# A change to a kernel

A Trainium2 kernel in raw Bass. Each change is traced through the code before it is run; then its result is given, and at the end why.

## The inputs

From the reference program:

~~~python
D_MODEL = 1024
BATCH = 1
SEQ = 256
DEPTH = 2
GRID_W = 64
CTX_LEN = 256
MLA_HEADS = 8
MLA_NOPE = 64
MLA_ROPE = 32
MLA_V = 64
MLA_Q_LORA = 256
MLA_KV_LORA = 128
MLA_SCALE = (MLA_NOPE + MLA_ROPE) ** -0.5
NA_HEADS = 4
NA_HEAD_DIM = 64
NA_WIN_R = 8
NA_WIN_C = 16
NA_COL_BLOCK = 16
NA_KEY_COLS = 32
NA_SCALE = NA_HEAD_DIM ** -0.5
FT_GROUPS = 4
FT_GROUP_DIM = 64
N_EXPERTS = 16
N_GROUPS = 4
EXPERTS_PER_GROUP = N_EXPERTS // N_GROUPS
TOP_K = 2
EXPERT_FF = 256
ROPE_THETA = 10000.0
NORM_EPS = 1e-6
Q_BLOCK = 128
NEG_INF = -1e30
N_BRANCH = 3
MLA_WIDTH = MLA_HEADS * MLA_V
NA_WIDTH = NA_HEADS * NA_HEAD_DIM
FT_WIDTH = FT_GROUPS * FT_GROUP_DIM
IN_SPLITS = (MLA_Q_LORA, MLA_KV_LORA, MLA_ROPE, NA_WIDTH, NA_WIDTH, NA_WIDTH, FT_WIDTH)
IN_WIDTH = sum(IN_SPLITS)
kernel_name = 'hybrid_mla_natten_fnet_groupmoe_block'
_drawn_inputs = setup_inputs
def setup_inputs(seed: int = 0) -> dict:
    key = jax.random.key(seed)
    ks = jax.random.split(key, 32)
    cnt = [0]
    def nrm(shape, scale):
        k = ks[cnt[0]]
        cnt[0] += 1
        return jax.random.normal(k, shape, jnp.float32) * scale
    D = D_MODEL
    L = DEPTH
    return {
        'x': nrm((BATCH, SEQ, D), 1.0),
        'c': nrm((BATCH, D), 1.0),
        'ctx': nrm((BATCH, CTX_LEN, D), 1.0),
        'c_ctx': nrm((D,), 1.0),
        'w_ada': nrm((L, D, 6 * D), 0.5 * D ** -0.5),
        'b_ada': nrm((L, 6 * D), 0.02),
        'norm1_g': 1.0 + nrm((L, D), 0.05),
        'norm2_g': 1.0 + nrm((L, D), 0.05),
        'w_in': nrm((L, D, IN_WIDTH), D ** -0.5),
        'q_norm_g': 1.0 + nrm((L, MLA_Q_LORA), 0.05),
        'w_q_up': nrm((L, MLA_Q_LORA, MLA_HEADS * (MLA_NOPE + MLA_ROPE)), MLA_Q_LORA ** -0.5),
        'kv_norm_g': 1.0 + nrm((L, MLA_KV_LORA), 0.05),
        'w_kv_up': nrm((L, MLA_KV_LORA, MLA_HEADS * (MLA_NOPE + MLA_V)), MLA_KV_LORA ** -0.5),
        'na_rpb': nrm((L, NA_HEADS, 2 * NA_WIN_R - 1, 2 * NA_WIN_C - 1), 0.1),
        'w_gate': nrm((L, D, N_BRANCH * D), D ** -0.5),
        'b_gate': nrm((L, N_BRANCH * D), 0.02),
        'w_br_mla': nrm((L, MLA_WIDTH, D), MLA_WIDTH ** -0.5),
        'w_br_na': nrm((L, NA_WIDTH, D), NA_WIDTH ** -0.5),
        'w_br_ft': nrm((L, FT_WIDTH, D), FT_WIDTH ** -0.5),
        'w_out': nrm((L, D, D), D ** -0.5),
        'router_w': nrm((D, N_EXPERTS), D ** -0.5),
        'router_bias': nrm((N_EXPERTS,), 0.01),
        'w_e_gate': nrm((L, N_EXPERTS, D, EXPERT_FF), D ** -0.5),
        'w_e_up': nrm((L, N_EXPERTS, D, EXPERT_FF), D ** -0.5),
        'w_e_down': nrm((L, N_EXPERTS, EXPERT_FF, D), EXPERT_FF ** -0.5),
        'final_norm_g': 1.0 + nrm((D,), 0.05),
    }
def setup_inputs(seed=0):
    import zlib
    import numpy as np
    out = dict(_drawn_inputs(seed))
    spreads = {}
    factors = {'q_norm_g': 6.754, 'kv_norm_g': 8.0, 'na_rpb': 8.0, 'b_gate': 5.925}
    for name, (base, spread) in spreads.items():
        noise = np.random.default_rng([zlib.crc32(name.encode()), seed]).standard_normal(out[name].shape)
        drawn = base * np.exp(spread * noise) if base else spread * noise
        out[name] = jnp.asarray(drawn.astype(out[name].dtype))
    for name, factor in factors.items():
        out[name] = (out[name] * factor).astype(out[name].dtype)
    return out
~~~

## The kernel

This version passes the check below. Parts that the changes do not touch are left out, as marked.

~~~python
from contextlib import ExitStack
import concourse.bass as bass
from concourse import mybir
import numpy as np
F32 = mybir.dt.float32
F32R = mybir.dt.float32r
ALU = mybir.AluOpType
ACT = mybir.ActivationFunctionType
AX = mybir.AxisListType.X
P = 128
D = 1024
KB = D // P
S_LAT = 256
S_CTX = 256
T = S_LAT + S_CTX
DEPTH = 2
# ... lines 17 to 29 left out
MOD = 6 * KB
CH = 2048
# ... lines 32 to 37 left out
RAW = 5
HALF = CH // 2
# ... lines 40 to 49 left out
def build(nc, wts, xin, vecs, rope, dft, biases, out):
    ctx = ExitStack()
    with ctx:
        base = nc.sbuf_base + (-nc.sbuf_base) % 64
        at = [base]
        def place(name, shape, dt, off=None):
            size = 4 * int(np.prod(shape[1:]))
            o = at[0] if off is None else off
            if off is None:
                at[0] += size + (-size) % 32
            return nc.alloc_sbuf_tensor_at(name, shape, dt, offset=o)
        x = place("x", [P, KB, T], F32)
        h_at = at[0]
        h_hi = place("h_hi", [P, KB, T], F32R)
        h_lo = place("h_lo", [P, KB, T], F32R)
        xc = nc.alloc_sbuf_tensor_at("xc", [P, KB, T], F32, offset=h_at)
        raw = place("raw", [P, RAW, CH], F32)
        raw_at = at[0] - 4 * RAW * CH
        lo = place("lo", [P, RAW, CH], F32R, raw_at)
# ... lines 69 to 78 left out
        mod = place("mod", [P, DEPTH, MOD, 2], F32)
        coef = place("coef", [P, DEPTH, 2, KB, 2], F32)
# ... lines 81 to 85 left out
        before = place("before", [P, P], F32)
# ... lines 87 to 90 left out
        A0 = at[0]
        K1 = 1024
# ... lines 93 to 118 left out
        xtok = place("xtok", [P, 4, D], F32, A0)
        htok_hi = place("htok_hi", [P, 4, D], F32R, A0 + 16 * K1)
        htok_lo = place("htok_lo", [P, 4, D], F32R, A0 + 32 * K1)
        hu = place("hu", [P, 5, D], F32, A0 + 4 * K1)
        yring = place("yring", [P, 2, D], F32, A0 + 24 * K1)
        yt = place("yt", [P, 4, D], F32, A0 + 4 * K1)
# ... lines 125 to 132 stand in the diff
        zeros = place("zeros", [P, D], F32, A0 + 64 * K1)
        rt = place("rt", [P, 14, 4, N_EXP], F32, R0)
        shw = place("shw", [P, 2, KB, N_EXP], F32, R0)
        pairs6 = place("pairs6", [P, 4, 4, 8], F32, R0 + 2 * 256)
        wins = place("wins", [P, 4, 4, 8], F32, R0 + 4 * 256)
        shift = place("shift", [P, 2, N_EXP], F32, R0 + 14 * 256)
# ... lines 139 to 166 left out
        gates_by_slot = nc.dram_tensor("gates_by_slot", [7 * P, 4], F32).ap()
        y_by_slot = [nc.dram_tensor(f"y_by_slot{l}", [(6 - 2 * l) * P + 1, D], F32).ap() for l in range(DEPTH)]
        shift_by_stream = nc.dram_tensor("shift_by_stream", [2, D], F32).ap()
        bank = [ctx.enter_context(nc.psum_tensor(f"bank{i}", [P, 512], F32)) for i in range(8)]
        def sem(name):
# ... lines 172 to 178 stand in the diff
        x_in = [sem(f"x_in{a}") for a in range(4)]
        ada_used = sem("ada_used")
        ada_rows = sem("ada_rows")
        ada_turned = sem("ada_turned")
        ada_mod = sem("ada_mod")
        cst_in = [sem(f"cst_in{l}") for l in range(DEPTH)]
        nab_in = [sem(f"nab_in{l}") for l in range(DEPTH)]
# ... lines 186 to 211 left out
        gxhi_done = sem("gxhi_done")
# ... lines 213 to 253 left out
        w_used = sem("w_used")
# ... lines 255 to 262 left out
        def results(n, banks=None, chunk=False):
            got = []
# ... lines 265 to 275 left out
        def items(l):
            got = []
# ... lines 278 to 290 left out
        plan = []
        for l in range(DEPTH):
# ... lines 293 to 331 left out
            n_unit = 4 + n_ext
            shares = [(0, 1), (4,), (5,), (2, 3), (6,)] if l == 0 else [(0, 1), (2,), (3,), (4,)]
            n_step = 4 * len(shares)
# ... lines 335 to 343 left out
            s["gu"] = [results(2, [0, 1] if i else [4, 5], chunk=True) if len(shares[i // 4]) == 2
                       else results(1, [i % 2], chunk=True) for i in range(n_step)]
            s["hdT"] = [results(1, [2])[0] for i in range(n_step)]
            s["Y"] = {}
            for p, units in enumerate(shares):
                for a, u_ in enumerate(units):
                    s["Y"][u_] = results(2, [4 + 2 * a, 5 + 2 * a] if len(units) == 2 else
# ... lines 351 to 353 left out
            plan.append(s)
# ... lines 355 to 359 left out
        ada = [at_ for pair in pairs for at_ in pair]
# ... lines 361 to 366 left out
        first = {}
        home = []
        stream = [("ada", 0), ("ada", 1), ("mix", 0), ("ada", 2), ("ada", 3), ("ada", 4), ("ada", 5), ("mix", 1),
                  ("ada", 6), ("ada", 7)]
        ring_slot = [0, 1, 2, 3, 4, 0, 1, 3, 4, 0]
        n_split = 0
        n_dram = DEPTH * N_ADA
        for l in range(DEPTH):
            n_step = plan[l]["n_step"]
            first["in", l] = n_split
            first["moe", l] = n_split + N_MIX
            home += [n_dram + i for i in range(N_MIX)]
            e0 = n_dram + N_MIX
            for i in range(n_step):
                at_ = [(l, i // 4, e0 + 3 * (i % 4) + a) for a in range(3)]
                home += at_[:2]
                if i > 0:
                    home.append(down_at)
                down_at = at_[2]
            home.append(down_at)
            n_end = n_split + N_MIX + 3 * n_step
            stream += [("mix", s) for s in range(n_split + (2 if l == 0 else 0), n_split + N_IN + N_UP)]
            late = [("mix", s) for s in range(n_split + N_IN + N_UP, n_end)]
            if l > 0:
                kept = len(stream)
                stream.append(late.pop(0))
            stream += [("ada", 2 * pair_at[l, i] + a) for i in range(len(plan[l]["items"])) if (l, i) in pair_at
                       for a in range(2)]
            stream += late
            n_split = n_end
            n_dram += N_MIX + 3 * N_EXP
        at_ada = {n: p for p, (kind, n) in enumerate(stream) if kind == "ada"}
        at_mix = {n: p for p, (kind, n) in enumerate(stream) if kind == "mix"}
# ... lines 400 to 409 stand in the diff
                step += 1
        ring_turn, ring_prev, last_in = [], [], {}
        for p, slot_ in enumerate(ring_slot):
            ring_prev.append(last_in.get(slot_))
            ring_turn.append(ring_slot[:p].count(slot_))
            last_in[slot_] = p
        def in_halves(p):
            kind, n = stream[p]
            return kind == "mix" and any(first["moe", l] <= n < first["moe", l] + 3 * plan[l]["n_step"] for l in range(DEPTH))
        def raw_wait(p, a):
# ... lines 420 to 428 stand in the diff
            return 6 + g % 2 if g < n_early else 7
        def group_rows(g):
            return rows0[:, g % 2, :] if g < n_early else rows[:, g % 2, :]
        def up_chunk(l, i):
            return first["moe", l] + (3 * i - 1 if i else 0)
        def down_chunk(l, i):
            return first["moe", l] + min(3 * i + 4, 3 * plan[l]["n_step"] - 1)
        def step_halves(l, i):
            got = []
            if i < plan[l]["n_step"]:
                got += range(2 * up_chunk(l, i), 2 * up_chunk(l, i) + 4)
            if i > 0:
                got += range(2 * down_chunk(l, i - 1), 2 * down_chunk(l, i - 1) + 2)
            return got
        def units_of(l, i):
            return plan[l]["shares"][i // 4]
        def parts(l, i):
            return (0, 1) if len(units_of(l, i)) == 2 else (i % 2,)
        def halves_before(l, i):
            return sum(len(units_of(a, b)) for a in range(l + 1) for b in range(plan[a]["n_step"] if a < l else i))
        def turned_at(l, i):
            if i in (2, 3):
                return {a: 4 * (i - 2) + a for a in range(4)}
            if 4 <= i < 12:
# ... lines 453 to 464 stand in the diff
                        kind, n = stream[ring_prev[p]]
                        if kind == "ada":
                            sp.wait_ge(ada_used, n + 1)
                        else:
                            sp.wait_ge(w_used, 2 * n + (a + 1 if in_halves(p) else 2))
                    sp.dma_start(raw_of(p)[:, o:o1], src[:, o:o1]).then_inc(raw_full[ring_slot[p]][a], 16)
            for a in range(4):
                sp.dma_start(x[:, 2 * a:2 * a + 2, :], xin[:, 2 * a:2 * a + 2, :]).then_inc(x_in[a], 16)
            groups = {}
            for p, (kind, n) in enumerate(stream):
                if (kind, n) == ("mix", first["in", 1] + 2):
                    sp.wait_ge(yt_in, 64)
                if kind == "ada":
                    l, c = ada[n]
                    load(p, wts[l * N_ADA + c])
                elif isinstance(home[n], int):
                    load(p, wts[home[n]])
                else:
                    l, u, c = home[n]
                    if (l, u) not in groups:
                        if u < 2:
                            sp.wait_ge(gx_done, 2 * l + u + 1)
                        r = plan[l]["code"][u]
                        groups[l, u] = sp.value_load(group_of_step[0:1, r:r + 1], min_val=0, max_val=N_GRP - 1)
                    load(p, wts[bass.ds(groups[l, u] * 12 + c, 1)].rearrange("o p n -> (o p) n"))
            for a in range(4):
                sp.wait_ge(y_done, 2 * a + 2)
                sp.dma_start(out[:, 2 * a:2 * a + 2, :], x[:, 2 * a:2 * a + 2, 0:S_LAT]).then_inc(y_out, 16)
            sp.wait_ge(y_out, 64)
        @block.gpsimd
        def _(pool):
# ... lines 496 to 518 left out
            for l in range(DEPTH):
# ... lines 520 to 530 left out
                nt, ns = (4, 2) if l == 0 else (2, 1)
                L = plan[l]
                n_unit = L["n_unit"]
                if l == 0:
# ... lines 535 to 537 left out
                    for u_ in range(2, n_unit):
                        pool.dma_start(by_slot[u_ * P:(u_ + 1) * P, :], zeros[:]).then_inc(zeros_put, 16)
# ... lines 540 to 553 left out
                if l == 0:
# ... lines 555 to 557 left out
                    pool.wait_ge(zeros_put, 16 * (n_unit + 1))
# ... lines 559 to 576 left out
                for u_ in L["order"][:-1]:
                    for b, was in L["Y"][u_]:
                        pool.wait_ge(free[b], was + 1)
                    pool.dma_start(y_by_slot[l][u_ * P:(u_ + 1) * P, :], yring[:, u_ % 2, :]).then_inc(y_put[u_ % 2], 16)
                for a in range(2):
                    pool.wait_ge(y_put[a], 16 * (3 * l + (n_unit - 1) // 2))
# ... lines 583 to 586 left out
        def _(act):
            n_sq = [0]
            n_norm = [0]
            def half_high(g):
# ... lines 591 to 593 left out
                if g >= N_HI:
                    act.wait_ge(w_used, g - N_HI + 1)
                nc.scalar.copy(w_hi[:, g % N_HI, :], raw_of(c)[:, o:o + HALF]).then_inc(hi_done, 1)
# ... lines 597 to 599 left out
            def chunk_done(s):
                act.wait_ge(w_used, 2 * s + 2)
# ... lines 602 to 629 left out
            def mod_rows(g):
# ... lines 631 to 633 left out
                nc.scalar.copy(group_rows(g), bank[group_bank(g)][:]).then_inc(ada_rows, 1)
            def copies(l, nt):
                n0 = l * KB
                for kb in range(KB):
# ... lines 638 to 647 left out
                    for st in range(nt // S_LAT):
                        c = slice(st * S_LAT, (st + 1) * S_LAT)
                        ins = nc.scalar.activation(h_hi[:, kb, c], tmp[:, kb % 2, c], ACT.Identity,
                                                   bias=mod[:, l, kb, st:st + 1])
# ... lines 652 to 669 left out
            for l in range(DEPTH):
# ... lines 671 to 679 left out
                for i, (b, was) in enumerate(L["qlat"]):
                    nc.scalar.copy(lat[:, i, 0:nq], bank[b][:, 0:nq]).then_inc(lat_done, 1)
# ... lines 682 to 685 left out
                nc.scalar.copy(lat[:, 2, :], bank[b][:]).then_inc(lat_done, 1)
# ... lines 687 to 694 left out
                for i, (b, was) in enumerate(L["naq"]):
                    nc.scalar.activation(naq[:, i, 0:nq], bank[b][:, 0:nq], ACT.Identity, scale=NA_SCALE).then_inc(free[b], 1)
# ... lines 697 to 699 left out
                def lat_high(i):
                    n = nq if i < 2 else T
                    act.wait_ge(latn_done, 3 * l + i + 1)
                    nc.scalar.copy(lat_hi[:, i, 0:n], lat[:, i, 0:n]).then_inc(lathi_done, 1)
# ... lines 704 to 709 left out
                for i, (b, was) in enumerate(L["nak"]):
                    nc.scalar.copy(nak[:, i, :], bank[b][:]).then_inc(free[b], 1)
                high(s0 + 6)
                chunk_done(s0 + 5)
                for i in range(0, nq // P, 2):
                    b, was = L["navu"][i]
                    nc.scalar.copy(u[:, i, :], bank[b][:, CW:2 * CW]).then_inc(ua_done, 1)
                high(s0 + 7)
                for i in (0, 2):
                    b, was = L["navu"][i]
                    nc.scalar.copy(nav[:, i, :], bank[b][:, 0:CW]).then_inc(free[b], 1)
                def spectrum(g):
                    b, was = L["ftp"][g]
                    act.wait_ge(full[b], nth(b, was))
                    nc.scalar.copy(fpq[g % 2][:], bank[b][:]).then_inc(free[b], 1)
                def fourier_high(g):
# ... lines 726 to 728 left out
                    nc.scalar.copy(o_sp[:, 6 + g % 2, 0, t0:t0 + S_LAT], bank[b][:, 0:S_LAT]).then_inc(ohi_done, 1)
                def keys(i):
# ... lines 731 to 733 left out
                    nc.scalar.copy(k[0:64, 2 * i + 1, :], bank[b][64:128, :]).then_inc(free[b], 1)
# ... lines 735 to 744 left out
                for i in (0, 2):
                    b, was = L["vup"][i]
                    act.wait_ge(full[b], nth(b, was))
                    nc.scalar.copy(v[:, i, :], bank[b][:]).then_inc(free[b], 1)
# ... lines 749 to 751 left out
                def softmax(i):
                    kind, h, q0, k0, nk = its[i]
                    for qb in range(2):
                        b, was = L["S"][i][qb]
                        act.wait_ge(max_done, 2 * (n0 + i) + qb + 1)
                        nc.scalar.activation(prob[:, i % 2, qb, 0:nk * P], bank[b][:, 0:nk * P], ACT.Exp,
                                             bias=smx[:, i % 2, 2 + qb:3 + qb], scale=1.0,
# ... lines 759 to 764 left out
                def out_high(i):
                    kind, h, q0, k0, nk = its[i]
# ... lines 767 to 769 left out
                    nc.scalar.copy(o_sp[:, ob, 0, q0:q0 + S_LAT], bank[b][:, 0:S_LAT]).then_inc(ohi_done, 1)
# ... lines 771 to 790 left out
                for j in range(N_MERGE):
                    M = L["merge"][j]
                    for a in range(3):
# ... lines 794 to 796 left out
                        for c in range(2):
# ... lines 798 to 801 left out
                            nc.scalar.activation(g3[:, a, c, 0:nq], bank[b][:, 0:nq], ACT.Sigmoid,
                                                 bias=vec[:, col:col + 1]).then_inc(free[b], 1)
                    for c in range(2):
                        half_high(2 * s + 4 + c)
                        act.wait_ge(m_done, 2 * (N_MERGE * l + j) + c + 1)
                        nc.scalar.copy(m_hi[:, 2 * j + c, 0:nq], g3[:, 0, c, 0:nq]).then_inc(mhi_done, 1)
                    s += 1
                preload(ACT.Sqrt)
                nt, ns = nq // P, nq // S_LAT
                for j in range(N_OUT):
# ... lines 812 to 818 left out
                    if ns == 2 and j >= 2:
# ... lines 820 to 822 left out
                        nc.scalar.copy(sh4[0:4, (j - 2) * 512:(j - 1) * 512], bank[b][0:4, :]).then_inc(free[b], 1)
# ... lines 824 to 830 left out
                nc.scalar.copy(lrow[:, 0:nq], bank[b][:, 0:nq]).then_inc(lrow_done, 1)
# ... lines 832 to 834 left out
                nc.scalar.activation(rs[:, 0:nt], bank[L["norm2"][0][0]][:, 0:nt], ACT.Sqrt, bias=eps[:, 0:1],
# ... lines 836 to 843 left out
                for t in range(nt):
                    nc.scalar.activation(htok_hi[:, t, :], xtok[:, t, :], ACT.Identity, scale=rs[:, t:t + 1])\
                      .then_inc(htok_done, 1)
                preload(ACT.Silu)
                n_step, n_unit = L["n_step"], L["n_unit"]
                def slot_rows():
                    b, was = L["ind"][0]
                    act.wait_ge(full[b], nth(b, was))
                    nc.scalar.copy(in_slot[0:4, :], bank[b][0:4, 0:2 * P]).then_inc(free[b], 1)
                if ns == 2:
                    slot_rows()
                half_high(2 * s)
                for r in range(KB // 2):
                    b, was = L["gs"][r]
                    act.wait_ge(full[b], nth(b, was))
                    if ns == 2:
                        ins = nc.scalar.copy(h_hi[:, 2 * r:2 * r + 2, 0:2 * P], bank[b][:].rearrange("p (k n) -> p k n", k=2))
                    else:
                        for kb in (2 * r, 2 * r + 1):
                            ins = nc.scalar.activation(h_hi[:, kb, 0:2 * P], bank[b][:, kb % 2 * 2 * P:kb % 2 * 2 * P + 2 * P],
                                                       ACT.Identity, bias=mod[:, l, 24 + kb, 0:1])
# ... lines 865 to 868 left out
                half_high(2 * s + 3)
                i0 = 0 if l == 0 else plan[0]["n_step"]
                last = n_unit - 1
                def more(g):
                    if g + N_HI < N_HALF:
                        half_high(g + N_HI)
# ... lines 875 to 884 stand in the diff
                    for r, (b, was) in zip(parts(l, i), L["gu"][i]):
                        nc.scalar.activation(s_act[:, r, :], bank[b][:, 0:FF], ACT.Silu).then_inc(silu_done, 1)
                def hidden_high(i):
                    b, was = L["hdT"][i]
                    n = FF * len(L["gu"][i])
                    act.wait_ge(full[b], nth(b, was))
                    nc.scalar.copy(hdT_hi[:, i % 2, 0:n], bank[b][:, 0:n]).then_inc(hdhi_done, 1)
                def rows_out(p):
                    chunk_done(down_chunk(l, 4 * p + 3))
                    for u_ in L["shares"][p]:
                        b, was = L["Y"][u_][0]
                        if u_ >= 2:
                            act.wait_ge(y_put[u_ % 2], 16 * (3 * l + L["order"].index(u_) // 2))
                        nc.scalar.copy(yring[:, u_ % 2, 0:512], bank[b][:]).then_inc(free[b], 1)
                def rows_high():
                    chunk_done(down_chunk(l, n_step - 1))
                    for c, (b, was) in enumerate(L["Y"][last]):
                        nc.scalar.copy(yl_hi[:, c * 512:(c + 1) * 512], bank[b][:]).then_inc(yhi_done, 1)
                for i in range(n_step + 1):
                    hs = step_halves(l, i)
                    blocks = turned_at(l, i)
                    if i == n_step:
# ... lines 907 to 924 left out
                    if i == 0:
                        b, was = L["row"][0]
                        act.wait_ge(full[b], nth(b, was))
                        nc.scalar.copy(sbr[:, 0:nq], bank[b][:, 0:nq]).then_inc(free[b], 1)
# ... lines 929 to 932 left out
                n_after = T if l + 1 < DEPTH else S_LAT
# ... lines 934 to 941 left out
        def _(dve):
# ... lines 943 to 947 left out
            def half_low(g):
# ... lines 949 to 951 left out
                nc.vector.tensor_tensor(lo_of(c)[:, o:o + HALF], raw_of(c)[:, o:o + HALF],
                                        w_hi[:, g % N_HI, :].bitcast(F32), ALU.subtract).then_inc(lo_done, 1)
# ... lines 954 to 956 left out
            def chunk_done(s):
                dve.wait_ge(w_used, 2 * s + 2)
# ... lines 959 to 1059 left out
            for l in range(DEPTH):
# ... lines 1061 to 1085 left out
                def lat_low(i):
                    n = nq if i < 2 else T
                    dve.wait_ge(lathi_done, 3 * l + i + 1)
                    nc.vector.tensor_tensor(lat_lo[i][:, 0:n], lat[:, i, 0:n], lat_hi[:, i, 0:n].bitcast(F32),
                                            ALU.subtract).then_inc(latlo_done, 1)
# ... lines 1091 to 1126 left out
                def keys(i):
# ... lines 1128 to 1130 left out
                    else:
                        dve.wait_ge(w_used, 2 * s0 + 15)
# ... lines 1133 to 1152 left out
                def maxima(i):
                    kind, h, q0, k0, nk = its[i]
# ... lines 1155 to 1165 left out
                def normalise(i):
                    kind, h, q0, k0, nk = its[i]
# ... lines 1168 to 1173 left out
                def out_low(i):
                    kind, h, q0, k0, nk = its[i]
# ... lines 1176 to 1206 left out
                for j in range(N_MERGE):
                    M = L["merge"][j]
# ... lines 1209 to 1211 left out
                    def gated(a, c):
                        bg, wasg = M["gate"][2 * a + c]
                        dve.wait_ge(free[bg], wasg + 1)
# ... lines 1215 to 1229 left out
                    dve.wait_ge(w_used, 2 * s + 1)
# ... lines 1231 to 1246 left out
                nt, ns = nq // P, nq // S_LAT
# ... lines 1248 to 1313 left out
                nc.vector.tensor_tensor(by_stream, by_stream, shift[:, 0:ns, :].rearrange("p s (o e) -> p s o e", o=1)
                                        .to_broadcast([P, ns, nt // ns, N_EXP]), ALU.add).then_inc(z_done, 1)
# ... lines 1316 to 1408 left out
                n_unit, n_step = L["n_unit"], L["n_step"]
                last = n_unit - 1
# ... lines 1411 to 1417 left out
                else:
                    stt(group_of_step[:, 1:4], past_of[:, 0:3], 1.0, ahead[:, 1:4], ALU.mult, ALU.subtract).then_inc(gx_done, 1)
                t0 = 0 if l == 0 else 4
                for t in range(nt):
                    dve.wait_ge(htok_done, t0 + t + 1)
                    nc.vector.scalar_tensor_tensor(out=htok_lo[:, t, :], in0=xtok[:, t, :], scalar=rs[:, t:t + 1],
# ... lines 1424 to 1433 stand in the diff
                    dve.wait_ge(gshi_done, KB // 2 * l + r + 1)
                    if ns == 2:
                        ins = nc.vector.tensor_tensor(h_lo[:, 2 * r:2 * r + 2, 0:2 * P], bank[b][:].rearrange("p (k n) -> p k n", k=2),
                                                      h_hi[:, 2 * r:2 * r + 2, 0:2 * P].bitcast(F32), ALU.subtract)
                    else:
                        for kb in (2 * r, 2 * r + 1):
                            ins = stt(h_lo[:, kb, 0:2 * P], bank[b][:, kb % 2 * 2 * P:kb % 2 * 2 * P + 2 * P], mod[:, l, 24 + kb, 0:1],
                                      h_hi[:, kb, 0:2 * P].bitcast(F32), ALU.add, ALU.subtract)
# ... lines 1442 to 1460 left out
                if ns == 2:
                    dve.wait_ge(shift_in, 32)
                for t in range(nt):
                    (stt(xtok[:, t, :], xtok[:, t, :], rs[:, t:t + 1], shrow[:, t // 2, :], ALU.mult, ALU.add) if ns == 2 else
                     nc.vector.tensor_scalar(xtok[:, t, :], xtok[:, t, :], rs[:, t:t + 1], None, ALU.mult))                        .then_inc(hrows_done, 1)
                i0 = 0 if l == 0 else plan[0]["n_step"]
                def more(g):
                    if g + N_HI < N_HALF:
# ... lines 1469 to 1479 stand in the diff
                        dve.wait_ge(silu_done, halves_before(l, i) + a + 1)
                        nc.vector.scalar_tensor_tensor(out=hid[:, r, :], in0=bank[b][:, FF:2 * FF],
                                                       scalar=gsl[:, u_, i % 4:i % 4 + 1], in1=s_act[:, r, :],
                                                       op0=ALU.mult, op1=ALU.mult).then_inc(free[b], 1)
                def hidden_low(i):
                    b, was = L["hdT"][i]
                    n = FF * len(L["gu"][i])
                    dve.wait_ge(hdhi_done, i0 + i + 1)
                    nc.vector.tensor_tensor(hdT_lo[:, i % 2, 0:n], bank[b][:, 0:n], hdT_hi[:, i % 2, 0:n].bitcast(F32),
                                            ALU.subtract).then_inc(free[b], 1)
                def rows_out(p):
                    chunk_done(down_chunk(l, 4 * p + 3))
                    for u_ in L["shares"][p]:
                        b, was = L["Y"][u_][1]
                        if u_ >= 2:
                            dve.wait_ge(y_put[u_ % 2], 16 * (3 * l + L["order"].index(u_) // 2))
                        nc.vector.tensor_copy(yring[:, u_ % 2, 512:1024], bank[b][:]).then_inc(free[b], 1)
                def rows_low():
                    for c, (b, was) in enumerate(L["Y"][last]):
                        dve.wait_ge(yhi_done, 2 * l + c + 1)
                        nc.vector.tensor_tensor(yl_lo[:, c * 512:(c + 1) * 512], bank[b][:],
                                                yl_hi[:, c * 512:(c + 1) * 512].bitcast(F32), ALU.subtract)\
                          .then_inc(free[b], 1)
                def onto_x(m, b, was):
                    dve.wait_ge(full[b], nth(b, was))
                    for st in range(nq // S_LAT):
                        t = slice(st * S_LAT, (st + 1) * S_LAT)
                        ins = nc.vector.scalar_tensor_tensor(
                            out=x[:, m, t], in0=bank[b][:, t], scalar=mod[:, l, 40 + m, st:st + 1],
                            in1=x[:, m, t], op0=ALU.mult, op1=ALU.add)
                    ins.then_inc(free[b], 1)
                for i in range(n_step + 1):
                    hs = step_halves(l, i)
                    blocks = turned_at(l, i)
                    if i == n_step:
# ... lines 1515 to 1564 left out
            dve.wait_ge(spread_used, DEPTH + 1)
# ... lines 1566 to 1570 left out
        def _(pe):
# ... lines 1572 to 1576 left out
            def three(o, l_hi, l_lo, r_hi, r_lo, start, stop):
                nc.tensor.matmul(o, l_hi, r_hi, start=start, stop=False)
                nc.tensor.matmul(o, l_hi, r_lo, start=False, stop=False)
                return nc.tensor.matmul(o, l_lo, r_hi, start=False, stop=stop)
# ... lines 1581 to 1617 left out
            def feature_half(s, a, results_, nt):
# ... lines 1619 to 1622 left out
                for kb in range(4 * a, 4 * a + 4):
                    for c, (b, was) in enumerate(results_):
                        wh, wl = wide(s, kb, c * P)
                        ins = three(bank[b][:, 0:nt], wh, wl, h_hi[:, kb, 0:nt], h_lo[:, kb, 0:nt],
                                    kb == 0, kb == KB - 1)
                ins.then_inc(w_used, 1)
# ... lines 1629 to 1633 left out
            def condition_half(m, half):
# ... lines 1635 to 1640 left out
                if m == n_early and half == 0:
                    pe.wait_ge(free[plan[0]["ada"][0]], plan[0]["ada"][1])
# ... lines 1643 to 1672 left out
            for l in range(DEPTH):
# ... lines 1674 to 1682 left out
                def latent(kb):
                    pe.wait_ge(hlo_done, l * KB + kb + 1)
                    pe.wait_ge(lo_done, 2 * s0 + kb // 2 + 1)
                    for c, (b, was) in enumerate(L["qlat"] + L["kvlat"]):
                        n = nq if c < 2 else T
                        wh, wl = wide(s0 + kb // 4, kb % 4, c * P, P, 512)
                        ins = three(bank[b][:, 0:n], wh, wl, h_hi[:, kb, 0:n], h_lo[:, kb, 0:n], kb == 0, kb == KB - 1)
                    if kb % 2 == 1:
                        ins.then_inc(w_used, 1)
# ... lines 1692 to 1714 left out
                for half in range(4):
                    s = s0 + 4 + half // 2
                    pe.wait_ge(lo_done, 2 * s + half % 2 + 1)
                    for i, res in enumerate(L["navu"]):
# ... lines 1719 to 1723 left out
                        for kb in (2 * half, 2 * half + 1):
                            wh, wl = wide(s, kb % 4, 0, n, 512)
                            ins = three(bank[b][:, 0:n], h_hi[:, kb, t], h_lo[:, kb, t], wh, wl, kb == 0, kb == KB - 1)
                    ins.then_inc(w_used, 1)
# ... lines 1728 to 1730 left out
                def query(h):
# ... lines 1732 to 1734 left out
                    for kb in range(2):
                        pe.wait_ge(lo_done, 2 * (s0 + 6) + kb + 1)
                        wh, wl = wide(s0 + 6, kb, h * P, P, 1024)
                        ins = three(bank[b][:, 0:nq], wh, wl, lat_hi[:, kb, 0:nq], lat_lo[kb][:, 0:nq], kb == 0, kb == 1)
                        if h == HEADS - 1:
                            ins.then_inc(w_used, 1)
# ... lines 1741 to 1760 left out
                def key(i):
# ... lines 1762 to 1765 left out
                    wh, wl = wide(s0 + 7, 0, i * P)
                    three(bank[b][:], wh, wl, lat_hi[:, 2, :], lat_lo[2], True, True)\
                        .then_inc(full[b] if i < 3 else w_used, 1)
                def value(i):
# ... lines 1770 to 1773 left out
                    wh, wl = wide(s0 + 7, 0, HALF, 512)
                    three(bank[b][:], lat_hi[:, 2, i * P:(i + 1) * P], lat_lo[2][:, i * P:(i + 1) * P], wh, wl, True, True)\
                        .then_inc(full[b] if i < 3 else w_used, 1)
# ... lines 1777 to 1794 left out
                def score_block(i, qb):
                    kind, h, q0, k0, nk = its[i]
# ... lines 1797 to 1815 left out
                def turn_probs(i):
                    kind, h, q0, k0, nk = its[i]
# ... lines 1818 to 1827 left out
                def values(i):
                    kind, h, q0, k0, nk = its[i]
# ... lines 1830 to 1856 left out
                for j in range(N_MERGE):
                    M = L["merge"][j]
# ... lines 1859 to 1863 left out
                    for half in range(2):
                        pe.wait_ge(lo_done, 2 * s + half + 1)
                        for c in range(2):
                            for a, (k0, k1) in (((0, (0, 4)),), ((1, (4, 6)), (2, (6, 8))))[half]:
                                b, was = M["br"][c][a]
                                claim((b, was))
                                for kb in range(k0, k1):
                                    wh, wl = wide(s, kb, c * P)
# ... lines 1872 to 1875 left out
                        ins.then_inc(w_used, 1)
                    s += 1
                nt, n_step, n_unit = nq // P, L["n_step"], L["n_unit"]
                ns, last = nq // S_LAT, n_unit - 1
# ... lines 1880 to 1915 left out
                for j in range(N_OUT):
                    for res in L["out"][j]:
                        claim(res)
                    for a in range(2):
                        pe.wait_ge(lo_done, 2 * s + a + 1)
                        for c, (b, was) in enumerate(L["out"][j]):
                            for kb in range(4 * a, 4 * a + 4):
                                pe.wait_ge(mlo_done, 8 * l + kb + 1)
                                wh, wl = wide(s, kb, c * P)
# ... lines 1925 to 1928 left out
                        ins.then_inc(w_used, 1)
# ... lines 1930 to 1994 left out
                def gathered_high(kb):
                    b, was = L["gs"][kb // 2]
# ... lines 1997 to 2004 left out
                def gathered_low(kb):
                    b, was = L["gs"][kb // 2]
                    o = kb % 2 * 2 * P
                    for t in range(nt):
                        pe.wait_ge(htlo_done, t0 + t + 1)
                        ins = nc.tensor.matmul(bank[b][:, o:o + 2 * P], htok_lo[:, t, kb * P:(kb + 1) * P], perm[:, t, :],
                                               start=False, stop=(ns == 1 and t == nt - 1), skip_group_check=True)
                    if ns == 2:
# ... lines 2013 to 2020 left out
                if ns == 2:
# ... lines 2022 to 2024 left out
                def up(i, a):
                    s = up_chunk(l, i) + a // 2
# ... lines 2027 to 2030 left out
                    if i % 4 == 0 and i > 0 and a == 0:
                        for bg, wasg in L["gx"][0:KB] if units_of(l, i)[-1] in turned_units(l, 0) else L["gx"]:
                            pe.wait_ge(free[bg], wasg + 1)
                    for u_, (b, was) in zip(units_of(l, i), L["gu"][i]):
                        for kb in (2 * a, 2 * a + 1):
# ... lines 2036 to 2045 stand in the diff
                    claim((b, was))
                    for a, (r, (bg, wasg)) in enumerate(zip(parts(l, i), L["gu"][i])):
                        pe.wait_ge(free[bg], wasg + 1)
                        for f in range(2):
                            o = a * FF + f * P
                            ins = nc.tensor.transpose(bank[b][:, o:o + P], hid[:, r, f * P:(f + 1) * P], ident[:])
                    ins.then_inc(full[b], 1)
                def down(i):
# ... lines 2054 to 2056 left out
                    if j == 0:
                        for u_ in units_of(l, i):
                            for res in L["Y"][u_]:
                                claim(res)
                    pe.wait_ge(free[bt], wast + 1)
                    for kb in range(2):
                        pe.wait_ge(lo_done, 2 * s + kb + 1)
                        for a, u_ in enumerate(units_of(l, i)):
                            o = a * FF + kb * P
                            for c, (b, was) in enumerate(L["Y"][u_]):
                                wh, wl = wide(s, kb, c * 512, 512, 1024)
                                ins = three(bank[b][:], hdT_hi[:, i % 2, o:o + P], hdT_lo[:, i % 2, o:o + P],
                                            wh, wl, j == 0 and kb == 0, j == 3 and kb == 1)
                        ins.then_inc(w_used, 1)
                def rows_turned(n):
# ... lines 2072 to 2074 left out
                    for r, u_ in enumerate(turned_units(l, n)):
                        kb = n % KB
                        ins = nc.tensor.transpose(bank[b][:, r * P:(r + 1) * P], hu[:, u_ - 2, kb * P:(kb + 1) * P], ident[:])
# ... lines 2078 to 2085 left out
                def back_last(m):
# ... lines 2087 to 2090 left out
                    c = slice(m * P, (m + 1) * P)
# ... lines 2092 to 2165 left out
def _chunks(i):
    got = [_over_width(i["w_ada"][l]) for l in range(DEPTH)]
# ... lines 2168 to 2195 left out
def _vectors(i):
# ... lines 2197 to 2201 left out
    cols.append(np.tile(i["router_bias"][None], (P, 1)))
# ... lines 2203 to 2256 left out
~~~

## The check

Each version is built for the chip and then run in the instruction-level simulator with its race detector on. The run must end, and the outputs must be finite and agree with the reference within bounds. A version can fail by a data race, a semaphore race, a deadlock, NaN or inf, wrong values, a read of memory that it has not written, or a refusal by the build. The simulator fills memory that was never written with NaN and refuses most reads of bytes that still belong to an earlier tile.

## Change 1, to the kernel above

~~~diff
--- before.py
+++ after.py
@@ -125,8 +125,10 @@
         tq = place("tq", [P, 2, T], F32, A0 + 24 * K1)
         yl_hi = place("yl_hi", [P, D], F32R, A0 + 20 * K1)
         yl_lo = place("yl_lo", [P, D], F32R, A0)
-        hx_hi = place("hx_hi", [P, KB, 3 * P], F32R, A0 + 32 * K1)
-        hx_lo = place("hx_lo", [P, KB, 3 * P], F32R, A0 + 44 * K1)
+        hx_hi = place("hx_hi", [P, 3, KB, P], F32R, A0 + 32 * K1)
+        hx_lo = place("hx_lo", [P, 3, KB, P], F32R, A0 + 44 * K1)
+        more_raw = [place(f"more_raw{a}", [P, CH], F32, A0 + (36 + 12 * a) * K1) for a in range(2)]
+        more_lo = [place(f"more_lo{a}", [P, CH], F32R, A0 + (36 + 12 * a) * K1) for a in range(2)]
         shrow = place("shrow", [P, 2, D], F32, A0 + 48 * K1)
         perm = place("perm", [P, 4, 2 * P], F32R, A0 + 56 * K1)
         permT = place("permT", [P, T], F32R, A0 + 60 * K1)
@@ -172,7 +174,7 @@
             return ctx.enter_context(nc.semaphore(name))
         full = [sem(f"bank_full{i}") for i in range(8)]
         free = [sem(f"bank_free{i}") for i in range(8)]
-        raw_full = [[sem(f"raw_full{i}_{a}") for a in range(2)] for i in range(RAW)]
+        raw_full = [[sem(f"raw_full{i}_{a}") for a in range(2)] for i in range(RAW + 2)]
         hi_done = sem("hi_done")
         lo_done = sem("lo_done")
         vec_in = sem("vec_in")
@@ -400,10 +402,15 @@
         assert sorted(at_ada) == list(range(len(ada)))
         N_HALF = 2 * n_split
         ring = (1, 2, 4, 0, 3)
+        wide_ring = [(first["moe", l] + (40, 5)[l], first["moe", l] + 3 * plan[l]["n_step"]) for l in range(DEPTH)]
         step = 0
         while len(ring_slot) < len(stream):
             p = len(ring_slot)
-            if p > kept and stream[p][0] == "ada":
+            kind, n = stream[p]
+            r = [n - a for a, b in wide_ring if a <= n < b] if kind == "mix" else []
+            if False:
+                ring_slot.append(RAW + r[0] % 7)
+            elif p > kept and stream[p][0] == "ada":
                 ring_slot.append(ring[(step + (p - kept - 1) % 4) % 5])
             else:
                 ring_slot.append(ring[step % 5])
@@ -420,9 +427,9 @@
             a = a if in_halves(p) else 0
             return raw_full[ring_slot[p]][a], 16 * sum(ring_slot[b] == ring_slot[p] and (a == 0 or in_halves(b)) for b in range(p + 1))
         def raw_of(p):
-            return raw[:, ring_slot[p], :]
+            return more_raw[ring_slot[p] - RAW] if ring_slot[p] >= RAW else raw[:, ring_slot[p], :]
         def lo_of(p):
-            return lo[:, ring_slot[p], :]
+            return more_lo[ring_slot[p] - RAW] if ring_slot[p] >= RAW else lo[:, ring_slot[p], :]
         def acc_from(n):
             return 7 + 5 * (n // 2) if n else 0
         def group_bank(g):
@@ -453,12 +460,17 @@
                 return {1: KB + i - 4}
             return {}
         def turned_units(l, n):
-            return range(2, 4) if (n < KB) == (l > 0) else range(4, plan[l]["n_unit"])
+            return (2, 3) if (n < KB) == (l > 0) else tuple(range(plan[l]["n_unit"] - 1, 3, -1))
         block = ctx.enter_context(nc.Block())
         @block.sync
         def _(sp):
             sp.dma_start(vec[:], vecs).then_inc(vec_in, 16)
             def load(p, src):
+                if ring_slot[p] >= RAW and stream[p][1] - wide_ring[0][0] in (0, 1):
+                    sp.wait_ge(w_used, 2 * up_chunk(0, 11) + 4)
+                elif ring_slot[p] >= RAW and stream[p][1] - wide_ring[1][0] in (0, 1):
+                    bg, wasg = plan[1]["gs"][-1]
+                    sp.wait_ge(free[bg], wasg + 1)
                 parts_ = ((0, HALF), (HALF, CH)) if in_halves(p) else ((0, CH),)
                 for a, (o, o1) in enumerate(parts_):
                     if ring_prev[p] is not None:
@@ -875,10 +887,12 @@
                 def extra_high(n):
                     b, was = L["gx"][n]
                     act.wait_ge(full[b], nth(b, was))
-                    w = P * len(turned_units(l, n))
-                    to = h_hi[:, n % KB, 2 * P:4 * P] if turned_units(l, n)[0] == 2 else hx_hi[:, n % KB, 0:w]
-                    (nc.scalar.copy(to, bank[b][:, 0:w]) if ns == 2 else
-                     nc.scalar.activation(to, bank[b][:, 0:w], ACT.Identity, bias=mod[:, l, 24 + n % KB, 0:1]))\
+                    k_ = len(turned_units(l, n))
+                    to = (h_hi[:, n % KB, 2 * P:4 * P].rearrange("p (u n) -> p u n", u=2) if turned_units(l, n)[0] == 2 else
+                          hx_hi[:, 0:k_, n % KB, :])
+                    got = bank[b][:, 0:k_ * P].rearrange("p (u n) -> p u n", u=k_)
+                    (nc.scalar.copy(to, got) if ns == 2 else
+                     nc.scalar.activation(to, got, ACT.Identity, bias=mod[:, l, 24 + n % KB, 0:1]))\
                         .then_inc(gxhi_done, 1)
                 def silu(i):
                     chunk_done(up_chunk(l, i) + 1)
@@ -1424,10 +1438,10 @@
                                                    in1=htok_hi[:, t, :].bitcast(F32), op0=ALU.mult, op1=ALU.subtract)\
                       .then_inc(htlo_done, 1)
                 dve.wait_ge(htlo_done, t0 + nt)
-                def unshifted(to, hi, kb, b, n):
+                def unshifted(to, hi, kb, got):
                     if ns == 2:
-                        return nc.vector.tensor_tensor(to, bank[b][:, 0:n], hi.bitcast(F32), ALU.subtract)
-                    return nc.vector.scalar_tensor_tensor(out=to, in0=bank[b][:, 0:n], scalar=mod[:, l, 24 + kb, 0:1],
+                        return nc.vector.tensor_tensor(to, got, hi.bitcast(F32), ALU.subtract)
+                    return nc.vector.scalar_tensor_tensor(out=to, in0=got, scalar=mod[:, l, 24 + kb, 0:1],
                                                           in1=hi.bitcast(F32), op0=ALU.add, op1=ALU.subtract)
                 def gathered_low(r):
                     b, was = L["gs"][r]
@@ -1469,11 +1483,11 @@
                         half_low(g + N_HI)
                 def extra_low(n):
                     b, was = L["gx"][n]
-                    w = P * len(turned_units(l, n))
-                    dve.wait_ge(gxhi_done, 2 * KB * l + n + 1)
-                    to, hi = ((h_lo[:, n % KB, 2 * P:4 * P], h_hi[:, n % KB, 2 * P:4 * P]) if turned_units(l, n)[0] == 2 else
-                              (hx_lo[:, n % KB, 0:w], hx_hi[:, n % KB, 0:w]))
-                    unshifted(to, hi, n % KB, b, w).then_inc(free[b], 1)
+                    k_ = len(turned_units(l, n))
+                    to, hi = ([h[:, n % KB, 2 * P:4 * P].rearrange("p (u n) -> p u n", u=2) for h in (h_lo, h_hi)]
+                              if turned_units(l, n)[0] == 2 else [h[:, 0:k_, n % KB, :] for h in (hx_lo, hx_hi)])
+                    dve_in = bank[b][:, 0:k_ * P].rearrange("p (u n) -> p u n", u=k_)
+                    unshifted(to, hi, n % KB, dve_in).then_inc(free[b], 1)
                 def hidden(i):
                     for a, (r, (b, was)) in enumerate(zip(parts(l, i), L["gu"][i])):
                         u_ = units_of(l, i)[a]
@@ -2036,10 +2050,12 @@
                             if i == 0:
                                 bg, wasg = L["gs"][kb // 2]
                                 pe.wait_ge(free[bg], wasg + 1)
-                            hh, hl = (h_hi, h_lo) if u_ < 4 else (hx_hi, hx_lo)
-                            c = slice(u_ % 4 * P, u_ % 4 * P + P)
+                            if u_ < 4:
+                                hh, hl = [h[:, kb, u_ * P:u_ * P + P] for h in (h_hi, h_lo)]
+                            else:
+                                hh, hl = [h[:, L["n_unit"] - 1 - u_, kb, :] for h in (hx_hi, hx_lo)]
                             wh, wl = wide(s, kb % 4, 0, 512, 512)
-                            ins = three(bank[b][:], hh[:, kb, c], hl[:, kb, c], wh, wl, kb == 0, kb == KB - 1)
+                            ins = three(bank[b][:], hh, hl, wh, wl, kb == 0, kb == KB - 1)
                     ins.then_inc(w_used, 1)
                 def turn(i):
                     b, was = L["hdT"][i]
~~~

### Trace

1. The hunks in order.
 - `hx_hi`, `hx_lo` go from `[P, KB, 3 * P]` to `[P, 3, KB, P]` at the same offsets; `more_raw`, `more_lo` are placed at A0+36K and A0+48K.
 - `raw_full` grows from `RAW` to `RAW + 2` pairs.
 - `wide_ring` is added, with a slot branch under `if False:`.
 - `raw_of`, `lo_of` choose the new buffers for slots of RAW or more.
 - `turned_units` returns tuples, with the extra units in descending order.
 - `load` gains two waits for slots of RAW or more.
 - `extra_high` (ACT) writes through 3-D views and increments `gxhi_done`.
 - `unshifted` takes a PSUM view in place of a bank and a width.
 - `extra_low` (DVE) is rewritten over `h_lo`, `h_hi`, `hx_lo`, `hx_hi` and the `gx` banks.
 - `up` (PE) indexes `hx_*` by unit, then `kb`.

2. Sizes. Each `hx` tensor is 3·8·128·4 = 12288 bytes both before and after, so 32K..44K and 44K..56K from A0 are kept. `more_raw[0]` covers 36K..44K and `more_raw[1]` covers 48K..56K, inside those ranges. Every one passes an explicit `off`, so `at[0]` does not move and no space is added.

3. Can any DMA land in `more_raw` over live `hx` units? The only append of a slot of 5 or more is `ring_slot.append(RAW + r[0] % 7)` under `if False:`. Every slot therefore comes from `ring`, values 0 to 4, through the same two branches as before. Both new `load` conditions begin with `ring_slot[p] >= RAW`, which is false for all p, so the added waits are never emitted. The four extra semaphores are never used. `r` is computed from `first["moe", l]`, filled for both layers by then. This part is inert, and cannot block SP.

4. Unit order. For l=0 the shares name units 0 to 6, so `n_unit` = 7. At n=0, `(n < KB) == (l > 0)` is True == False, giving `tuple(range(6, 3, -1))` = (6, 5, 4); at n=8 it gives (2, 3). For l=1 `n_unit` = 5: n=0 gives (2, 3), and n=8 gives (4,). In `rows_turned`, `for r, u_ in enumerate(turned_units(l, n))` puts unit 6 at bank columns 0..127, unit 5 at 128..255, and unit 4 at 256..383. Is `up` in the same order? It reads `h[:, L["n_unit"] - 1 - u_, kb, :]`: unit 6 is index 0, unit 4 is index 2; for l=1 unit 4 is index 0. The positions agree. Units 2 and 3 use `h_hi[:, kb, u_ * P:u_ * P + P]`, columns 256..511, matching `2 * P:4 * P`.

5. Shapes and legality. For l=0, n=0, `k_` = 3: `got` is [128, 3, 128] from 384 PSUM columns, and `hx_hi[:, 0:3, 0, :]` is [128, 3, 128] with a 1024-element unit step. The middle trip n=8 has `k_` = 2 with `to` split from 256 columns. The last, l=1, n=15, has `k_` = 1 and `kb` = 7. Partitions stay in dim 0, and each DVE instruction takes one PSUM tensor input plus `hi` from SBUF, which is legal. The `hi.bitcast(F32)` keeps 4-byte elements. The matmul operands in `up` are contiguous 128-column rows.

6. Overlap of `hx_lo` with `shrow` (48K..56K). For l=0, units at indices 1 and 2 of `hx_lo` cover 48K..56K, where the old layout also overlapped. `shrow` is read by DVE in the `hrows_done` loop, which precedes the definitions of `more` and `extra_low` on the same queue. The extent of the reuse is not widened by the layout.

7. What orders `extra_low` with `extra_high`? ACT does `act.wait_ge(full[b], nth(b, was))`, writes `to`, then `.then_inc(gxhi_done, 1)`. The old `extra_low` held `dve.wait_ge(gxhi_done, 2 * KB * l + n + 1)`, i.e. 1 at l=0, n=0; 9 at n=8; 32 at l=1, n=15. The diff removes that line, and the new body is only `b, was`, `k_`, `to, hi`, `dve_in`, and the instruction through `unshifted`. No wait takes its place in the function; `unshifted` holds none either.

8. Two orderings went with that line. The first is ACT's write of `hi` before DVE's read of it: `hx_hi[:, 0:3, 0, :]` at n=0. The second is transitive: DVE had no `full[b]` wait of its own, and learned through ACT that PE had finished the transposes into the `gx` bank. Both are gone, so DVE can read the bank while PE still writes it. The skill's overview says engines run in parallel unless a semaphore lies between them, and its PSUM page makes a TensorE write against a VectorE read in one bank and quadrant a collision.

9. Could another wait close it? `more(g)` calls `half_low(g + N_HI)`, whose wait follows ACT's `half_high`; its exact lines are left out. `hi_done` is raised by `half_high` copies, not by `extra_high`, so it would cover a block only if ACT ran a later half after that block and DVE waited for that half before its `extra_low`. `silu_done` and `hdhi_done` could cover older blocks in a similar way. The loop bodies that call these, lines 907 to 924 and 1515 to 1564, are left out. Steps 2 and 3 of `turned_at` each hold four blocks, `{a: 4 * (i - 2) + a}`, so the pair runs once per quarter step, and in both engines' loops a block must be ordered with its own counterpart. The printed lines hold no such order; the dedicated wait was the one that carried n exactly.

10. A second consequence: `unshifted(...).then_inc(free[b], 1)` now releases the bank without knowing that ACT has read it. PE waits on `free[bg], wasg + 1` before the layer's later `up`, and takes it as proof that `hx_hi` and `hx_lo` are both written. With DVE ahead, PE may overwrite the bank while ACT is still at work.

11. Forecast. The layout, the unit order and the disabled ring hold. The fault is the dropped `gxhi_done` wait: DVE's read of `hi` and of the `gx` bank is unordered with ACT's write and PE's transposes, with ACT's write first at l=0, i=2, n=0. The race detector should report it before stale values could reach an output. The remaining doubt is an indirect order in unseen loop lines.

Verdict before the run: it fails with a data race (chance of passing: 4 in 100).

### Result

The version failed with a data race.

~~~text
PsumBankConflict: PSUM bank conflict (core 0): DVE READ(bank3) and the earlier Activation READ(bank3) both use PSUM bank 3, partitions 0-31, and nothing orders them: the earlier instruction is Activation instruction #310 and engine DVE is only synchronized with Activation instructions through #309.
Prior Instruction I-2845 : ACT TensorCopy wait:S[bank_full3]>=16 out=[dt.float32r@hx_hi_109_set:[[3072, 128], [1024, 3], [1, 128]]] in=[dt.float32@bank3_set:[[512, 128], [1, 384]]]  update:S[gxhi_done]++1
Current Instruction I-5323 : DVE TensorTensor out=[dt.float32r@hx_lo_110_set:[[3072, 128], [1024, 3], [1, 128]]] in=[dt.float32@bank3_set:[[512, 128], [1, 384]], dt.float32@hx_hi_109_set:[[3072, 128], [1024, 3], [1, 128]]] op=AluOpType.subtract  update:S[bank_free3]++1
~~~

## Trying a fix

Step 7 found it: the dropped `gxhi_done` wait. Activation instruction #310 is `extra_high`'s copy of `bank3` into `hx_hi`, which raises `gxhi_done`; DVE, synchronized only through #309, runs `extra_low`'s subtract on both. The repair must restore that wait with its old count, 1 at l=0, n=0.

~~~diff
--- before.py
+++ after.py
@@ -1488,4 +1488,5 @@
                               if turned_units(l, n)[0] == 2 else [h[:, 0:k_, n % KB, :] for h in (hx_lo, hx_hi)])
                     dve_in = bank[b][:, 0:k_ * P].rearrange("p (u n) -> p u n", u=k_)
+                    dve.wait_ge(gxhi_done, 2 * KB * l + n + 1)
                     unshifted(to, hi, n % KB, dve_in).then_inc(free[b], 1)
                 def hidden(i):
~~~

`extra_high` still raises `gxhi_done` once per block, 16 per layer, so the old count fits and DVE again follows both ACT's write and, through it, PE's transposes. Only a wait known from the passing version returns, so no new deadlock is expected. The remaining risk is a second fault behind the first, in the reordered units or the 3-D views; steps 4 and 5 found both consistent. Chance of passing: 93 in 100.

The patched version passed the check.

The run confirms the restored wait: the check passes, though the patched version was not run on a chip. It cures the fault, because the same count orders each block's DVE reads after ACT's copy, as before the change. It gives up nothing of the layout, and the branch under `if False:` stays inert, so this pass says nothing about `more_raw`. The diff removes no other wait.

## Why change 1 failed

The PSUM page of the Trainium skill decides it: ScalarE and VectorE on one bank and quadrant collide, reads against reads included, whatever the bytes. Such reads mostly returned wrong data when measured, so on a chip these two could whenever they overlap (not run). Before the change, the wait on `gxhi_done` in `extra_low` kept the two reads apart and also ordered the write of `hi` before its read.

The trace in hindsight. The forecast was right, and step 7 decided it; its values recount to 1, 9 and 32. One detail is false: step 3 says that every slot comes from `ring`, but the first ten come from the literal `ring_slot` list; those are also 0 to 4, so its conclusion stands. Step 5's contiguous 128-column rows hold for `hh` and `hl` only; `wh` and `wl` are 512 columns wide, and the change leaves them as they were. Steps 8 and 11 named PE's writes and ACT's write of `hi`, while the message reports two reads of the bank, ACT's and DVE's, left unordered by the same missing wait; it does not show whether DVE was also unordered with PE. Step 9 rested on left-out loop lines; the result settles that doubt, since DVE's sync stops one ACT instruction short. Step 10's early release of the bank to PE was not run on its own; in the patched version the restored wait precedes that `free[b]` increment.

To carry over. When a function that reads a PSUM bank is rewritten, list the waits of its old body and find each, or another order that replaces it, in the new one; a wait for another engine's copy of the bank also keeps two reads of that bank apart.
